# A change to a kernel

A Trainium2 kernel in Tile. Each change is traced through the code before it is run; then its result is given, and at the end why.

## The inputs

From the reference program:

~~~python
D_MODEL = 1024
BATCH = 1
SEQ = 512
DEPTH = 1
CTX_LEN = 256
GRID_W = 64
CHUNK = 64
EPS = 1e-6
RET_HEADS = 4
RET_DK = 256
RET_DV = 512
RET_QK = RET_HEADS * RET_DK
RET_V = RET_HEADS * RET_DV
ROPE_THETA = 10000.0
ROPE_FREQS = RET_DK // 4
SSD_INNER = 2 * D_MODEL
SSD_HEADDIM = 64
SSD_HEADS = SSD_INNER // SSD_HEADDIM
SSD_GROUPS = 8
SSD_HPG = SSD_HEADS // SSD_GROUPS
SSD_STATE = 128
SSD_BC = SSD_GROUPS * SSD_STATE
SSD_CONV_W = 5
SSD_CONV_DIM = SSD_INNER + 2 * SSD_BC
SSD_NORM_GROUP = SSD_INNER // SSD_GROUPS
N_BRANCH = 2
IN_SIZES = (RET_QK, RET_QK, RET_V, RET_V, SSD_INNER, SSD_CONV_DIM, 2 * SSD_HEADS, N_BRANCH * D_MODEL)
IN_OFFSETS = tuple(int(o) for o in np.cumsum(IN_SIZES)[:-1])
IN_DIM = int(sum(IN_SIZES))
kernel_name = 'hybrid_retention_ssd_dit_layer'
_first_inputs = setup_inputs
~~~

The reference program's inputs, by name, type and shape:

~~~text
x: float32 [1, 512, 1024]
c: float32 [1, 1024]
ctx: float32 [1, 256, 1024]
c_ctx: float32 [1024]
w_mod: float32 [1, 1024, 3072]
b_mod: float32 [1, 3072]
norm_pre_w: float32 [1, 1024]
norm_post_w: float32 [1, 1024]
w_in: float32 [1, 1024, 14400]
ret_decay: float32 [1, 2, 4]
ret_gn_w: float32 [1, 2048]
ssd_conv_w: float32 [1, 5, 4096]
ssd_conv_b: float32 [1, 4096]
ssd_dt_bias: float32 [1, 2, 32]
ssd_a_log: float32 [1, 2, 32]
ssd_D: float32 [1, 32]
ssd_norm_w: float32 [1, 2048]
w_ret_o: float32 [1, 2048, 1024]
w_ssd_o: float32 [1, 2048, 1024]
w_out: float32 [1, 1024, 1024]
~~~

## The kernel

This version passes the check below. Parts that the changes do not touch are left out, as marked.

~~~python
from contextlib import ExitStack
import concourse.bass as bass
import concourse.tile as tile
from concourse import mybir
from concourse._compat import with_exitstack
F32 = mybir.dt.float32
F32R = mybir.dt.float32r
U32 = mybir.dt.uint32
AF = mybir.ActivationFunctionType
ALU = mybir.AluOpType
P = 128
D = 1024
KT = 8
LT = 512
LC = 256
NT = LT + LC
EPS = 1e-6
PADW = 776
CONVW = 772
UNIT = 1024
V_C = 0
V_BSH = V_C + 16
V_BSC = V_BSH + 8
V_NPRE = V_BSC + 8
V_GN = V_NPRE + 8
V_CW = V_GN + 16
V_CB = V_CW + 160
V_D = V_CB + 32
V_SN = V_D + 16
V_DTB = V_SN + 16
# ... lines 31 to 44 left out
def bc(ap, axis, n):
    shape = list(ap.shape)
    return ap.unsqueeze(axis).broadcast_to(shape[:axis] + [n] + shape[axis:])
def rev(ap):
    (ps, pn), (s, n) = list(ap.ap)
    return bass.AP(tensor=ap.tensor, offset=ap.offset + (n - 1) * s, ap=[[ps, pn], [-s, n]])
@with_exitstack
def hybrid_layer_kernel(ctx: ExitStack, tc: tile.TileContext, x, xc, vec, tab, msk, w_mod, bgate, npost,
                        w_q, w_k, w_v, w_g, w_z, w_xs, w_b, w_c, w_dt, w_gt, w_ro, w_so, w_out, w_gate, out):
    nc = tc.nc
    PS = bass.MemoryType.PSUM
# ... lines 56 to 62 stand in the diff
    nc.sync.dma_start(vt, vec)
    ident = ct([P, P], "ident")
    nc.sync.dma_start(ident, tab[:, T_ID:T_ID + P])
    nhalf = ct([P, 1], "nhalf")
    nc.gpsimd.memset(nhalf, -0.5)
    onesq = ct([P, P], "onesq")
    nc.gpsimd.memset(onesq, 1.0)
    wtok = ct([P, 6, 64], "wtok")
    ctok = ct([P, 2, 6, 64], "ctok")
    csil = ct([P, 16], "csil")
    etb = ct([P, 64, 4], "etb")
    nc.vector.tensor_scalar(vt[:, V_GN:V_GN + 16], vt[:, V_GN:V_GN + 16], 0.5, None, ALU.mult)
    nc.vector.tensor_scalar(vt[:, V_D:V_D + 16], vt[:, V_D:V_D + 16], 4.0, None, ALU.mult)
    shifts = ct([P, KT, 2], "shifts")
    scales = ct([P, KT, 2], "scales")
    rows_d = dp.tile([32, 4, 512], F32, name="rows_d", tag="rows_d")
    tot_d = dp.tile([64, 4], F32, name="tot_d", tag="tot_d")
    u_d = [[dp.tile([P, 512], F32, name=f"u{b}_{i}_d", tag=f"u{b}_{i}_d") for i in range(16)] for b in range(2)]
    ssq_d = dp.tile([8, LT], F32, name="ssq_d", tag="ssq_d")
    rst_d = dp.tile([8, LT], F32, name="rst_d", tag="rst_d")
    def col(i):
        return vt[:, i:i + 1]
    hp = hstack.enter_context(tc.tile_pool(name="hp", bufs=1))
    hh = hp.tile([P, KT, NT], F32R, name="hh", tag="hh")
    hl = hp.tile([P, KT, NT], F32R, name="hl", tag="hl")
    def wunit(src, eng=None):
        raw = wp.tile([P, UNIT], F32, name="wraw", tag="wraw")
        nc.sync.dma_start(raw, src)
        hi = wp.tile([P, UNIT], F32R, name="whi", tag="whi")
        lo = wp.tile([P, UNIT], F32R, name="wlo", tag="wlo")
        nc.scalar.copy(hi, raw)
        (eng or nc.vector).tensor_tensor(lo, raw, hi.bitcast(F32), ALU.subtract)
        return hi, lo
    def mm3(ps, pairs):
        n = len(pairs)
        for i, (a, b) in enumerate(pairs):
            ah, al = a
            bh, bl = b
            nc.tensor.matmul(ps, ah, bh, start=(i == 0), stop=False)
            nc.tensor.matmul(ps, ah, bl, start=False, stop=False)
            nc.tensor.matmul(ps, al, bh, start=False, stop=(i == n - 1))
    def projw(w, n=P):
        hi, lo = w
        hv = hi.rearrange("p (k c) -> p k c", k=KT)
        lv = lo.rearrange("p (k c) -> p k c", k=KT)
        return [(hv[:, k, :n], lv[:, k, :n]) for k in range(KT)]
    def hsl(lo_t, n):
        return [(hh[:, k, lo_t:lo_t + n], hl[:, k, lo_t:lo_t + n]) for k in range(KT)]
    def proj(ps, wk, t0, n):
        mm3(ps, list(zip(wk, hsl(t0, n))))
    def split(hi, lo, src, eng=None):
        nc.scalar.copy(hi, src)
        (eng or nc.vector).tensor_tensor(lo, src, hi.bitcast(F32), ALU.subtract)
    def log1p_exp(pool, y, e, shape, tag):
        s = pool.tile(shape, F32, name=f"{tag}s", tag=f"{tag}s")
        s2 = pool.tile(shape, F32, name=f"{tag}s2", tag=f"{tag}s2")
        nc.vector.tensor_scalar(s2, e, 2.0, None, ALU.add)
        nc.vector.reciprocal(s, s2)
        nc.vector.tensor_tensor(s, s, e, ALU.mult)
        nc.vector.tensor_tensor(s2, s, s, ALU.mult)
        nc.vector.tensor_scalar(y, s2, 1.0 / 17.0, None, ALU.mult)
        for k in range(7, 0, -1):
            nc.vector.scalar_tensor_tensor(y, y, 1.0 / (2 * k + 1), s2, ALU.add, ALU.mult)
        nc.vector.scalar_tensor_tensor(y, y, 1.0, s, ALU.add, ALU.mult)
        nc.vector.tensor_scalar(y, y, 2.0, None, ALU.mult)
    def rstd(dst, src, scale, eps):
        nc.gpsimd.tensor_scalar(dst, src, scale, eps, ALU.mult, ALU.add)
        nc.gpsimd.tensor_tensor(dst, dst, nhalf.broadcast_to(list(dst.shape)), ALU.pow)
    with ExitStack() as st:
# ... lines 132 to 159 stand in the diff
                junk = px.tile([P, D], F32, name="junk", tag="junk")
                nc.scalar.activation(junk, xn[:, i, :], AF.Square, accum_out=ssq[:, i:i + 1])
            rstd(rs[:, t0:t0 + n], ssq[:, t0:t0 + n], 1.0 / D, EPS)
            for i in range(t0, t0 + n):
# ... lines 164 to 170 stand in the diff
                    nc.scalar.copy(xt[:, k, t0 * P:(t0 + n) * P], ps)
# ... lines 172 to 184 stand in the diff
        def modulate(j, t0, n):
            for k in range(KT):
                hf = xt[:, k, t0:t0 + n]
                hhk = hh[:, k, t0:t0 + n]
                nc.vector.tensor_scalar(hf, hf, scales[:, k, j:j + 1], shifts[:, k, j:j + 1], ALU.mult, ALU.add)
                nc.scalar.copy(hhk, hf)
                eng = nc.vector if k % 2 == 0 else nc.gpsimd
                eng.tensor_tensor(hl[:, k, t0:t0 + n], hf, hhk.bitcast(F32), ALU.subtract)
        modulate(0, 0, LT)
        rows(4, 2)
        turn(4, 2)
        modulate(1, LT, LC)
    with ExitStack() as st:
# ... lines 198 to 206 stand in the diff
        nc.sync.dma_start(delta, tab[:, T_DEL:T_DEL + 1408])
        lg = rc.tile([P, 8], F32, name="lg", tag="lg")
        la = rc.tile([P, 8], F32, name="la", tag="la")
        rd = vt[:, V_RD:V_RD + 8]
        nc.scalar.activation(la, rd, AF.Abs)
        nc.scalar.activation(la, la, AF.Exp, scale=-1.0)
# ... lines 213 to 223 left out
        def rope(ps, c, t_cos, t_sin, hi, lo):
            sw = r2.tile([P, LT], F32, name="sw", tag="sw")
            nc.scalar.copy(sw[0:64, :], ps[64:128, :])
            nc.scalar.copy(sw[64:128, :], ps[0:64, :])
            t1 = r2.tile([P, LT], F32, name="t1", tag="t1")
            if c == 0:
                cosb = bc(tb[:, t_cos:t_cos + 8], 2, 64)
                sinb = bc(tb[:, t_sin:t_sin + 8], 2, 64)
            else:
                cosb = bc(tb[:, t_cos:t_cos + 64], 1, 8)
                sinb = bc(tb[:, t_sin:t_sin + 64], 1, 8)
            v3 = lambda a: a.rearrange("p (r c) -> p r c", r=8)
            nc.vector.tensor_tensor(v3(t1), v3(ps), cosb, ALU.mult)
            nc.gpsimd.tensor_tensor(v3(sw), v3(sw), sinb, ALU.mult)
            nc.vector.tensor_tensor(t1, t1, sw, ALU.add)
            split(hi, lo, t1)
# ... lines 240 to 254 stand in the diff
                ws = [wunit(w_v[h * 2 + b, half]) for half in range(2)]
                wv = []
                for hi, lo in ws:
                    a = hi.rearrange("p (k c) -> p k c", k=4)
# ... lines 259 to 265 stand in the diff
                          vl[:, 2 * tp:2 * tp + 2, b * 256:(b + 1) * 256], ps)
        def strip(h):
            e1 = r1.tile([P, 1408], F32, name="strip", tag="strip")
            nc.vector.tensor_scalar(e1, delta, lg[:, h:h + 1], None, ALU.mult)
            nc.vector.scalar_tensor_tensor(e1, delta, nlg[:, 4 + h:5 + h], e1, ALU.mult, ALU.min)
            nc.scalar.activation(e1, e1, AF.Exp)
            ec = r1.tile([P, 2, LT], F32, name="ec", tag="ec")
            for j in range(2):
                a, b = 896 - 128 * j, 128 - 128 * j
# ... lines 275 to 284 stand in the diff
                a = r2.tile([P, LT], F32, name="a", tag="a")
                nc.vector.tensor_tensor(a, ps, dec, ALU.mult)
                ah = r2.tile([P, LT], F32R, name="ah", tag="ah")
                al = r2.tile([P, LT], F32R, name="al", tag="al")
                split(ah, al, a)
                aq.append((ah, al))
            def av(i):
                ah, al = aq[i]
                for j in range(4):
                    sl = slice(j * P, (j + 1) * P)
                    nc.tensor.matmul(py[j], ah[:, sl], vh[:, i, :], start=(i == 0), stop=False)
                    nc.tensor.matmul(py[j], ah[:, sl], vl[:, i, :], start=False, stop=False)
                    nc.tensor.matmul(py[j], al[:, sl], vh[:, i, :], start=False, stop=(i == 5))
# ... lines 298 to 302 left out
            return py
        def norm(py):
            yn = r1.tile([P, 4, 512], F32, name="yn", tag="yn")
            mv = r2.tile([P, 4, 2], F32, name="mv", tag="mv")
            rs = r2.tile([P, 4], F32, name="rsr", tag="rsr")
            for j in range(4):
                s6 = r2.tile([P, 6], F32, name="s6", tag="s6")
                nc.vector.bn_stats(s6, py[j])
                nc.vector.bn_aggr(mv[:, j, :], s6)
            nc.gpsimd.tensor_scalar(rs, mv[:, :, 1], EPS, None, ALU.add)
            nc.gpsimd.tensor_tensor(rs, rs, nhalf.broadcast_to([P, 4]), ALU.pow)
            for j in range(4):
                nc.vector.tensor_scalar(yn[:, j, :], py[j], mv[:, j, 0:1], rs[:, j:j + 1], ALU.subtract, ALU.mult)
            return yn
        def gproj(h):
# ... lines 318 to 324 stand in the diff
                nc.vector.scalar_tensor_tensor(g2[:, d, :], th, 1.0, ps, ALU.add, ALU.mult)
# ... lines 326 to 332 stand in the diff
                nc.vector.scalar_tensor_tensor(u, ps, col(V_GN + h * 4 + d), g2[:, d, :], ALU.mult, ALU.mult)
                nc.sync.dma_start(u_d[0][h * 4 + d], u)
        def stepsizes():
            sp = st.enter_context(tc.tile_pool(name="sp", bufs=1))
# ... lines 337 to 347 stand in the diff
            nc.scalar.activation(e, u, AF.Abs, bias=col(V_DTB))
            nc.scalar.activation(e, e, AF.Exp, scale=-1.0)
            nc.vector.tensor_scalar(u, u, col(V_DTB), 0.0, ALU.add, ALU.max)
            dt = t("dt")
# ... lines 352 to 354 left out
            nc.scalar.activation(av, col(V_AL), AF.Exp)
# ... lines 356 to 361 left out
            fwd = (slice(0, 32), slice(64, 96))
            bwd = (slice(32, 64), slice(96, 128))
# ... lines 364 to 377 left out
            for half in range(2):
                n = 3 - 2 * half
                f, b = fwd[half], bwd[half]
# ... lines 381 to 395 left out
            ec = t("ecum")
            nc.vector.tensor_tensor(v6(ec), v6(cum), bc(start, 2, 64), ALU.add)
            nc.scalar.activation(ec, ec, AF.Exp)
            rest = t("rest")
            nc.vector.tensor_tensor(v6(rest), bc(tot, 2, 64), v6(cum), ALU.subtract)
            ew = t("ew")
            nc.vector.tensor_tensor(v6(ew), v6(rest), bc(toend, 2, 64), ALU.add)
# ... lines 403 to 408 left out
            nc.scalar.activation(ne, ln, AF.Exp, scale=-1.0)
# ... lines 410 to 420 left out
            for i, src in ((0, cum), (2, ec)):
                for d in range(2):
                    nc.sync.dma_start(rows_d[:, i + d, 0:384], src[d * 32:d * 32 + 32, :])
                    nc.sync.dma_start(rows_d[:, i + d, 384:512], src[64 + d * 32:64 + d * 32 + 32, 0:128])
            nc.sync.dma_start(tot_d[:, 0:3], et[0:64, :])
            nc.sync.dma_start(tot_d[:, 3:4], et[64:128, 0:1])
# ... lines 427 to 433 stand in the diff
                pv = ps.rearrange("p w (s c) -> p s w c", s=2)
                if i == 0:
                    nc.scalar.copy(view(wtok), pv)
                else:
                    near = i == 1
                    for d in range(2):
                        half = (0 if near else 1) if d == 0 else (1 if near else 0)
                        nc.scalar.copy(view(ctok[:, half])[:, :, :, d * 32:d * 32 + 32], pv[:, :, :, d * 32:d * 32 + 32])
            yield
        qkv(0)
        steps = stepsizes()
        for h in range(4):
            e1, ec = strip(h)
            py = attention(h, e1, ec)
            g2 = gproj(h)
            yn = norm(py)
            if h < 3:
                qkv(h + 1)
# ... lines 452 to 465 stand in the diff
        rawc = s1.tile([P, 516], F32, name="rawc", tag="rawc")
        for r in raws:
            nc.gpsimd.memset(r[:, 0:2], 0.0)
            nc.gpsimd.memset(r[:, 514:518], 0.0)
            nc.gpsimd.memset(r[:, 774:776], 0.0)
        nc.gpsimd.memset(rawc[:, 0:2], 0.0)
        nc.gpsimd.memset(rawc[:, 514:516], 0.0)
# ... lines 473 to 485 stand in the diff
                raw = rawc
                n = LT
            nc.scalar.copy(raw[:, 2:514], ps)
            acc = s2.tile([P, CONVW], F32, name="cacc", tag="cacc")[:, :n]
            w0 = V_CW + ctile * 5
            nc.vector.tensor_scalar(acc, raw[:, 0:n], col(w0), col(V_CB + ctile), ALU.mult, ALU.add)
            for i in range(1, 5):
                nc.vector.scalar_tensor_tensor(acc, raw[:, i:i + n], col(w0 + i), acc, ALU.mult, ALU.add)
            th = s1.tile([P, CONVW], F32, name="cth", tag="cth")[:, :n]
# ... lines 495 to 504 stand in the diff
                yield
            conv_tile(w_b[g], 16 + g, b2, True)
            yield
            conv_tile(w_c[g], 24 + g, c2, False)
# ... lines 509 to 527 stand in the diff
                if i < 4:
                    nc.scalar.copy(xtok[:, i, :], pt[:, 0:2, :].rearrange("p a b -> p (a b)"))
                v = s3.tile([P, 2, 4, 64], F32, name="vw", tag="vw")
                dirs = {0: slice(0, 1), 3: slice(1, 2)}.get(i, slice(0, 2))
                nd = dirs.stop - dirs.start
                w = wtok[:, i, :].rearrange("p (d h) -> p d h", d=2)[:, dirs, 4 * g:4 * g + 4]
                xv = pt[:, 0:2, :].rearrange("p a (b c) -> p (a b) c", c=64)
                nc.vector.tensor_tensor(v[:, dirs], bc(xv, 1, nd), bc(w, 3, 64), ALU.mult)
                vw[i] = v
            sts = [s1.tile([P, 512], F32, name=f"st{i}", tag=f"st{i}") for i in range(4)]
# ... lines 538 to 544 stand in the diff
                    sv = lambda s: s[:, d * 256:(d + 1) * 256].rearrange("p (h c) -> p h c", h=4)
                    nc.gpsimd.tensor_tensor(sv(sts[i + 1]), sv(sts[i]), bc(etv[:, d, 4 * g:4 * g + 4, j], 2, 64), ALU.mult)
# ... lines 547 to 558 stand in the diff
                h = 4 * g + i
                rows = s2.tile([P, 4, 512], F32, name="rows", tag="rows")
                nc.sync.dma_start(rows, rows_d[h].partition_broadcast(P))
                es = []
                for d in range(2):
                    e = s2.tile([P, LT], F32, name=f"e{d}", tag=f"e{d}")
                    cb = ctok[:, :, 0:4, d * 32 + h].rearrange("p s c -> p c s")
                    nc.gpsimd.tensor_tensor(v64(e), v64(rows[:, d, :]), bc(cb, 3, 64), ALU.add)
                    es.append(e)
                wgt = es[0]
                nc.vector.copy_predicated(wgt, maskL, es[1])
# ... lines 570 to 572 left out
                for d in range(2):
                    c = s2.tile([P, LT], F32, name=f"cd{d}", tag=f"cd{d}")
                    nc.gpsimd.tensor_tensor(c, c2, rows[:, 2 + d, :], ALU.mult)
                    cd.append(c)
                ready[i] = (wgt, cd)
            def outputs(i):
                wgt, cd = ready.pop(i)
                pr, q0, x0 = i // 2, 64 * (i % 2), i * 64
                for c in range(4):
                    sl = slice(c * P, (c + 1) * P)
                    o = py[pr][q0:q0 + 64, sl]
                    nc.tensor.matmul(o, sts[c][:, x0:x0 + 64], cd[0][:, sl], start=True, stop=False)
                    nc.tensor.matmul(o, sts[3 - c][:, 256 + x0:256 + x0 + 64], cd[1][:, sl], start=False, stop=False)
                    nc.tensor.matmul(o, xtok[:, c, x0:x0 + 64], wgt[:, sl], start=False, stop=True)
# ... lines 587 to 593 stand in the diff
            tokens(0)
            tokens(3)
            scores()
            weights(0)
            yield
# ... lines 599 to 602 left out
            yield
            step(1)
            step(2)
            yield
# ... lines 607 to 610 left out
            yield
            outputs(2)
            yield
            outputs(3)
            ys = s1.tile([P, 2, LT], F32, name="ys", tag="ys")
            sq = [s2.tile([P, LT], F32, name=f"cd{j}", tag=f"cd{j}") for j in range(2)]
            for j in range(2):
                d4 = col(V_D + 2 * g + j)
                nc.vector.scalar_tensor_tensor(ys[:, j, :], x2[:, j, 0:LT], d4, py[j], ALU.mult, ALU.add)
                nc.vector.tensor_tensor(ys[:, j, :], ys[:, j, :], z2[:, j, :], ALU.mult)
# ... lines 621 to 761 stand in the diff
def _layout(i):
    import numpy as np
    f = np.float32
    a = {k: np.asarray(v) for k, v in i.items()}
    def stat(w, n=P):
        k, m = w.shape
        return np.ascontiguousarray(w.reshape(k // P, P, m // n, n).transpose(2, 1, 0, 3)).reshape(m // n, P, -1)
    def chan(v):
        return v.reshape(-1, P).T
    def rep(v, n=P):
        return np.broadcast_to(v.reshape(1, -1), (n, v.size))
    w = a["w_in"][0]
    o = np.cumsum([0, 1024, 1024, 2048, 2048, 2048, 4096, 64, 2048])
    wq, wk, wv, wg, wz, wxbc, wdt, wgt = (w[:, o[j]:o[j + 1]] for j in range(8))
    r = {"x": a["x"][0], "xc": a["ctx"][0]}
    for n, m in (("w_q", wq), ("w_k", wk), ("w_g", wg), ("w_z", wz), ("w_xs", wxbc[:, :2048]),
                 ("w_b", wxbc[:, 2048:3072]), ("w_c", wxbc[:, 3072:]), ("w_gt", wgt)):
        r[n] = stat(m)
    wd = np.zeros((P, KT, P), f)
    wd[:, :, :64] = wdt.reshape(KT, P, 64).transpose(1, 0, 2)
    r["w_dt"] = wd.reshape(P, UNIT)
    r["w_v"] = wv.reshape(2, 4, P, 8, 256).transpose(3, 0, 2, 1, 4).reshape(8, 2, P, UNIT)
# ... lines 784 to 790 stand in the diff
    r["npost"] = a["norm_post_w"][0]
    v = np.zeros((P, V_N), f)
    v[:, V_C:V_C + 16:2] = chan(a["c"][0])
    v[:, V_C + 1:V_C + 16:2] = chan(a["c_ctx"])
    v[:, V_BSH:V_BSH + 8] = chan(bm[:1024])
    v[:, V_BSC:V_BSC + 8] = chan(bm[1024:2048])
    v[:, V_NPRE:V_NPRE + 8] = chan(a["norm_pre_w"][0])
    v[:, V_GN:V_GN + 16] = chan(a["ret_gn_w"][0])
    v[:, V_CW:V_CW + 160] = a["ssd_conv_w"][0].reshape(5, 32, P).transpose(2, 1, 0).reshape(P, 160)
    v[:, V_CB:V_CB + 32] = chan(a["ssd_conv_b"][0])
    v[:, V_D:V_D + 16] = chan(np.repeat(a["ssd_D"][0], 64))
    v[:, V_SN:V_SN + 16] = chan(a["ssd_norm_w"][0])
    v[:, V_DTB] = np.tile(a["ssd_dt_bias"][0].reshape(-1), 2)
    v[:, V_AL] = np.tile(a["ssd_a_log"][0].reshape(-1), 2)
    v[:, V_RD:V_RD + 8] = rep(a["ret_decay"][0].reshape(-1))
# ... lines 806 to 809 left out
    for ax, n in ((0, 8), (1, 64)):
        ang = (np.arange(n, dtype=f)[None, :] * np.tile(inv, 2)[:, None]).astype(np.float64)
        for qk, s in ((0, 1.0 / 16.0), (1, 1.0)):
            c0 = ((T_QC0, T_QC1), (T_KC0, T_KC1))[qk][ax]
            s0 = ((T_QS0, T_QS1), (T_KS0, T_KS1))[qk][ax]
            t[:, c0:c0 + n] = np.cos(ang).astype(f) * f(s)
# ... lines 816 to 821 left out
def kernel(**inputs):
# ... lines 823 to 828 left out
    for name in _NAMES:
        a = _np.ascontiguousarray(laid[name])
        arrays[f"in_{name}_dram"] = a
        args.append(nc.dram_tensor(f"in_{name}_dram", a.shape, mybir.dt.from_np(a.dtype), kind="ExternalInput").ap())
    for j, (shape, dtype) in enumerate(_OUTS):
        args.append(nc.dram_tensor(f"out_{j}_dram", shape, mybir.dt.from_np(_np.dtype(dtype)), kind="ExternalOutput").ap())
# ... lines 835 to 837 left out
    return r.results[0]["out_0_dram"].reshape(1, 512, 1024)
~~~

## The check

Each version is built for the chip and then run in the instruction-level simulator with its race detector on. The run must end, and the outputs must be finite and agree with the reference within bounds. A version can fail by a data race, a semaphore race, a deadlock, NaN or inf, wrong values, a read of memory that it has not written, or a refusal by the build. The simulator fills memory that was never written with NaN and refuses most reads of bytes that still belong to an earlier tile. Tile gives a tile its slot at its first write; tiles of one tag take their slots in the order in which the code first writes them, while other ready work may be reordered; a deadlock over slots is found when the kernel is built.

## Change 1, to the kernel above

~~~diff
--- before.py
+++ after.py
@@ -56,7 +56,12 @@
     cp = ctx.enter_context(tc.tile_pool(name="cp", bufs=1))
     wp = ctx.enter_context(tc.tile_pool(name="wp", bufs=3))
     dp = ctx.enter_context(tc.tile_pool(name="dp", bufs=1, space=bass.MemoryType.DRAM))
+    pp = ctx.enter_context(tc.tile_pool(name="pp", bufs=4, space=PS))
     hstack = ctx.enter_context(ExitStack())
+    def bank(shape=(P, 512)):
+        return pp.tile(list(shape), F32, name="pj", tag="pj")
+    def bank2(shape=(P, 512)):
+        return pp.tile(list(shape), F32, name="pb", tag="pb")
     def ct(shape, name, dt=F32):
         return cp.tile(shape, dt, name=name, tag=name)
     vt = ct([P, V_N], "vt")
@@ -132,28 +137,23 @@
         p0 = st.enter_context(tc.tile_pool(name="p0", bufs=1))
         pw = st.enter_context(tc.tile_pool(name="pw", bufs=3))
         px = st.enter_context(tc.tile_pool(name="px", bufs=3))
-        pm = st.enter_context(tc.tile_pool(name="pm", bufs=2, space=PS))
-        pt = st.enter_context(tc.tile_pool(name="pt", bufs=2, space=PS))
-        ptx = st.enter_context(tc.tile_pool(name="ptx", bufs=4, space=PS))
         th = p0.tile([P, 16], F32, name="csth", tag="csth")
         nc.scalar.activation(th, vt[:, V_C:V_C + 16], AF.Tanh, scale=0.5)
         nc.vector.scalar_tensor_tensor(csil, th, 1.0, vt[:, V_C:V_C + 16], ALU.add, ALU.mult)
         nc.vector.tensor_scalar(csil, csil, 0.5, None, ALU.mult)
-        modrow = p0.tile([2, 2 * D], F32, name="modrow", tag="modrow")
+        modrow = p0.tile([P, 2, 512], F32, name="modrow", tag="modrow")
         xn = p0.tile([P, 6, D], F32, name="xn", tag="xn")
         xt = p0.tile([P, KT, NT], F32, name="xt", tag="xt")
         ssq = p0.tile([P, 6], F32, name="ssq", tag="ssq")
         rs = p0.tile([P, 6], F32, name="rs", tag="rs")
-        def modblock(b):
-            ps = pm.tile([2, 512], F32, name="pmod", tag="pmod")
-            for half in range(2):
-                wt = pw.tile([P, 4, 512], F32, name="wmod", tag="wmod")
-                nc.sync.dma_start(wt, w_mod[b, half])
-                for k in range(4):
-                    kk = half * 4 + k
-                    nc.tensor.matmul(ps, csil[:, 2 * kk:2 * kk + 2], wt[:, k, :],
-                                     start=(kk == 0), stop=(kk == KT - 1))
-            nc.scalar.copy(modrow[:, b * 512:(b + 1) * 512], ps)
+        pmod = [bank2() for _ in range(2)]
+        def modk(k):
+            wt = pw.tile([P, 4, 512], F32, name="wmod", tag="wmod")
+            nc.sync.dma_start(wt, w_mod[k])
+            for b in range(4):
+                q0 = 64 * (b % 2)
+                nc.tensor.matmul(pmod[b // 2][q0:q0 + 2, :], csil[:, 2 * k:2 * k + 2], wt[:, b, :],
+                                 start=(k == 0), stop=(k == KT - 1))
         def rows(t0, n):
             for i in range(t0, t0 + n):
                 nc.sync.dma_start(xn[:, i, :], x[i * P:(i + 1) * P, :] if i < 4 else xc[(i - 4) * P:(i - 3) * P, :])
@@ -164,7 +164,7 @@
                 nc.vector.tensor_scalar(xn[:, i, :], xn[:, i, :], rs[:, i:i + 1], None, ALU.mult)
         def turn(t0, n):
             for k in range(KT):
-                ps = ptx.tile([P, n * P], F32, name="ptx", tag="ptx")
+                ps = bank([P, n * P])
                 for i in range(n):
                     nc.tensor.transpose(ps[:, i * P:(i + 1) * P], xn[:, t0 + i, k * P:(k + 1) * P], ident)
                 if k % 2:
@@ -172,13 +172,19 @@
                 else:
                     nc.vector.tensor_copy(xt[:, k, t0 * P:(t0 + n) * P], ps)
         rows(0, 4)
-        modblock(0)
+        for k in range(3):
+            modk(k)
         turn(0, 4)
-        for b in range(1, 4):
-            modblock(b)
-        pmt = pt.tile([P, 16, 2], F32, name="pmt", tag="pmt")
+        for k in range(3, KT):
+            modk(k)
+        pmt = bank([P, 16, 2])
+        for b in range(4):
+            q0 = 64 * (b % 2)
+            (nc.vector.tensor_copy if b % 2 else nc.scalar.copy)(modrow[q0:q0 + 2, b // 2, :], pmod[b // 2][q0:q0 + 2, :])
         for i in range(16):
-            nc.tensor.transpose(pmt[:, i, :], modrow[:, i * P:(i + 1) * P], ident[:2, :2])
+            b, c0 = i // 4, (i % 4) * P
+            q0 = 64 * (b % 2)
+            nc.tensor.transpose(pmt[:, i, :], modrow[q0:q0 + 2, b // 2, c0:c0 + P], ident[q0:q0 + 2, q0:q0 + 2])
         nc.vector.tensor_tensor(shifts, pmt[:, 0:8, :], bc(vt[:, V_BSH:V_BSH + 8], 2, 2), ALU.add)
         nc.vector.tensor_tensor(scales, pmt[:, 8:16, :], bc(vt[:, V_BSC:V_BSC + 8], 2, 2), ALU.add)
         nc.vector.scalar_tensor_tensor(scales, scales, 1.0, bc(vt[:, V_NPRE:V_NPRE + 8], 2, 2), ALU.add, ALU.mult)
@@ -198,9 +204,6 @@
         rc = st.enter_context(tc.tile_pool(name="rc", bufs=1))
         r1 = st.enter_context(tc.tile_pool(name="r1", bufs=1))
         r2 = st.enter_context(tc.tile_pool(name="r2", bufs=2))
-        pj = st.enter_context(tc.tile_pool(name="pjr", bufs=2, space=PS))
-        pss = st.enter_context(tc.tile_pool(name="pss", bufs=2, space=PS))
-        pav = st.enter_context(tc.tile_pool(name="pav", bufs=4, space=PS))
         tb = rc.tile([P, T_ID], F32, name="tb", tag="tb")
         nc.sync.dma_start(tb, tab[:, 0:T_ID])
         delta = rc.tile([P, 1408], F32, name="delta", tag="delta")
@@ -240,15 +243,15 @@
         def qkv(h):
             for c in range(2):
                 wk = projw(wunit(w_q[h * 2 + c]))
-                ps = pj.tile([P, LT], F32, name="pj", tag="pj")
+                ps = bank()
                 proj(ps, wk, 0, LT)
                 rope(ps, c, (T_QC0, T_QC1)[c], (T_QS0, T_QS1)[c], qh[:, c, :], ql[:, c, :])
             for c in range(2):
                 wk = projw(wunit(w_k[h * 2 + c]))
-                ps = pj.tile([P, LT], F32, name="pj", tag="pj")
+                ps = bank()
                 proj(ps, wk, 0, LT)
                 rope(ps, c, (T_KC0, T_KC1)[c], (T_KS0, T_KS1)[c], kh[:, c, 0:LT], kl[:, c, 0:LT])
-                ps = pj.tile([P, LC], F32, name="pj", tag="pj")
+                ps = bank([P, LC])
                 proj(ps, wk, LT, LC)
                 split(kh[:, c, LT:], kl[:, c, LT:], ps)
             for b in range(2):
@@ -259,7 +262,7 @@
                     l = lo.rearrange("p (k c) -> p k c", k=4)
                     wv += [(a[:, k, :], l[:, k, :]) for k in range(4)]
                 for tp in range(3):
-                    ps = pj.tile([P, 2, 256], F32, name="pj", tag="pj")
+                    ps = bank([P, 2, 256])
                     for j in range(2):
                         mm3(ps[:, j, :], list(zip(hsl((2 * tp + j) * P, P), wv)))
                     split(vh[:, 2 * tp:2 * tp + 2, b * 256:(b + 1) * 256],
@@ -275,10 +278,10 @@
                 nc.gpsimd.tensor_tensor(ec[:, j, :], e1[:, a:a + LT], e1[:, b:b + LT], ALU.add)
             return e1, ec
         def attention(h, e1, ec):
-            py = [pav.tile([P, 512], F32, name="pav", tag="pav") for _ in range(4)]
+            py = [bank2() for _ in range(4)]
             aq = []
             def scores(i):
-                ps = pss.tile([P, LT], F32, name="pss", tag="pss")
+                ps = bank()
                 sl = slice(i * P, (i + 1) * P)
                 mm3(ps, [((kh[:, c, sl], kl[:, c, sl]), (qh[:, c, :], ql[:, c, :])) for c in range(2)])
                 dec = e1[:, 640 - 128 * i:640 - 128 * i + LT] if i < 4 else ec[:, i - 4, :]
@@ -318,7 +321,7 @@
             g2 = r1.tile([P, 4, LT], F32, name="g2", tag="g2")
             for d in range(4):
                 wk = projw(wunit(w_g[h * 4 + d]))
-                ps = pj.tile([P, LT], F32, name="pj", tag="pj")
+                ps = bank()
                 proj(ps, wk, 0, LT)
                 th = r2.tile([P, LT], F32, name="gth", tag="sw")
                 nc.scalar.activation(th, ps, AF.Tanh, scale=0.5)
@@ -326,7 +329,7 @@
             return g2
         def finish(h, yn, g2):
             for d in range(4):
-                ps = pss.tile([P, LT], F32, name="pss", tag="pss")
+                ps = bank()
                 for j in range(4):
                     nc.tensor.transpose(ps[:, j * P:(j + 1) * P], yn[:, j, d * P:(d + 1) * P], ident)
                 u = r2.tile([P, LT], F32, name="u", tag="t1")
@@ -337,11 +340,11 @@
             t = lambda n, w=384: sp.tile([P, w], F32, name=n, tag=n)
             wk = projw(wunit(w_dt), 64)
             u = t("dtu")
-            ps = pj.tile([64, LT], F32, name="pj", tag="pj")
+            ps = bank([64, LT])
             proj(ps, wk, 0, LT)
             nc.scalar.copy(u[0:64, :], ps[:, 0:384])
             nc.scalar.copy(u[64:128, 0:128], ps[:, 384:512])
-            ps = pj.tile([64, LC], F32, name="pj", tag="pj")
+            ps = bank([64, LC])
             proj(ps, wk, LT, LC)
             nc.scalar.copy(u[64:128, 128:384], ps)
             e = t("dte")
@@ -427,7 +430,7 @@
             nc.sync.dma_start(etb, tot_d[:, :].partition_broadcast(P))
             yield
             for i, src in enumerate((ew, ln, far)):
-                ps = pj.tile([P, 3, P], F32, name="pj", tag="pj")
+                ps = bank([P, 3, P])
                 for w in range(3):
                     nc.tensor.transpose(ps[:, w, :], src[:, w * P:(w + 1) * P], ident)
                 view = lambda ap: ap.rearrange("p (s w) c -> p s w c", s=2)
@@ -452,14 +455,14 @@
             if h < 2:
                 next(steps)
             finish(h, yn, g2)
+    fstack = ctx.enter_context(ExitStack())
     with ExitStack() as st:
         s1 = st.enter_context(tc.tile_pool(name="s1", bufs=1))
         s2 = st.enter_context(tc.tile_pool(name="s2", bufs=2))
         s3 = st.enter_context(tc.tile_pool(name="s3", bufs=3))
-        pj = st.enter_context(tc.tile_pool(name="pjs", bufs=3, space=PS))
-        ptr = st.enter_context(tc.tile_pool(name="ptr", bufs=1, space=PS))
-        pus = st.enter_context(tc.tile_pool(name="pus", bufs=2, space=PS))
-        pyy = st.enter_context(tc.tile_pool(name="pyy", bufs=2, space=PS))
+        sA = st.enter_context(tc.tile_pool(name="sA", bufs=1))
+        sbx = st.enter_context(ExitStack())
+        sB = sbx.enter_context(tc.tile_pool(name="sB", bufs=1, side="right"))
         maskL = s1.tile([P, 512], U32, name="maskL", tag="maskL")
         nc.sync.dma_start(maskL, msk)
         raws = [s1.tile([P, PADW], F32, name=f"raw{i}", tag=f"raw{i}") for i in range(2)]
@@ -473,13 +476,13 @@
         nraw = [0]
         def conv_tile(src, ctile, dst, both):
             wk = projw(wunit(src))
-            ps = pj.tile([P, LT], F32, name="pj", tag="pj")
+            ps = bank()
             proj(ps, wk, 0, LT)
             if both:
                 raw = raws[nraw[0] % 2]
                 nraw[0] += 1
                 n = CONVW
-                pc = pj.tile([P, LC], F32, name="pj", tag="pj")
+                pc = bank([P, LC])
                 proj(pc, wk, LT, LC)
                 nc.scalar.copy(raw[:, 518:774], pc)
             else:
@@ -495,10 +498,11 @@
             nc.scalar.activation(th, acc, AF.Tanh, scale=0.5)
             nc.vector.scalar_tensor_tensor(dst, th, 1.0, acc, ALU.add, ALU.mult)
         def group_proj(g, res):
-            x2 = s2.tile([P, 2, CONVW], F32, name="x2", tag="x2")
-            b2 = s2.tile([P, CONVW], F32, name="b2", tag="b2")
-            c2 = s2.tile([P, LT], F32, name="c2", tag="c2")
-            z2 = s2.tile([P, 2, LT], F32, name="z2", tag="z2")
+            sg = sA if g % 2 else sB
+            x2 = sg.tile([P, 2, CONVW], F32, name="x2", tag="x2")
+            b2 = sg.tile([P, CONVW], F32, name="b2", tag="b2")
+            c2 = sg.tile([P, LT], F32, name="c2", tag="c2")
+            z2 = sg.tile([P, 2, LT], F32, name="z2", tag="z2")
             res += [x2, b2, c2, z2]
             for j in range(2):
                 conv_tile(w_xs[2 * g + j], 2 * g + j, x2[:, j, :], True)
@@ -509,19 +513,20 @@
             yield
             for j in range(2):
                 wk = projw(wunit(w_z[2 * g + j]))
-                ps = pj.tile([P, LT], F32, name="pj", tag="pj")
+                ps = bank()
                 proj(ps, wk, 0, LT)
                 th = s1.tile([P, CONVW], F32, name="cth", tag="cth")[:, :LT]
                 nc.scalar.activation(th, ps, AF.Tanh, scale=0.5)
                 nc.vector.scalar_tensor_tensor(z2[:, j, :], th, 1.0, ps, ALU.add, ALU.mult)
                 yield
+        late = []
         def group_scan(g, x2, b2, c2, z2):
             xtok = s1.tile([P, 4, 256], F32, name="xtok", tag="xtok")
             btok = s1.tile([P, 6, P], F32, name="btok", tag="btok")
             vw = {}
             def tokens(i):
                 c0 = i * P if i < 4 else 516 + (i - 4) * P
-                pt = ptr.tile([P, 3, P], F32, name="ptr", tag="ptr")
+                pt = bank([P, 3, P])
                 for j, s in enumerate((x2[:, 0, :], x2[:, 1, :], b2)):
                     nc.tensor.transpose(pt[:, j, :], s[:, c0:c0 + P], ident)
                 nc.scalar.copy(btok[:, i, :], pt[:, 2, :])
@@ -538,7 +543,7 @@
             etv = etb.rearrange("p (d h) c -> p d h c", d=2)
             def step(i):
                 f, b = i, 3 - i
-                pu = pus.tile([P, 512], F32, name="pu", tag="pu")
+                pu = bank()
                 nc.tensor.matmul(pu[:, 0:256], btok[:, f, :], vw[f][:, 0].rearrange("p h c -> p (h c)"), start=True, stop=True)
                 nc.tensor.matmul(pu[:, 256:512], btok[:, b, :], vw[b][:, 1].rearrange("p h c -> p (h c)"), start=True, stop=True)
                 for d, j in ((0, f), (1, b)):
@@ -547,12 +552,12 @@
                 nc.vector.tensor_tensor(sts[i + 1], sts[i + 1], pu, ALU.add)
             psc = []
             def scores():
-                ps = pus.tile([P, 4, P], F32, name="pu", tag="pu")
+                ps = bank2([P, 4, P])
                 for c in range(4):
                     sl = slice(c * P, (c + 1) * P)
                     nc.tensor.matmul(ps[:, c, :], b2[:, sl], c2[:, sl], start=True, stop=True)
                 psc.append(ps)
-            py = [pyy.tile([P, LT], F32, name="py", tag="py") for _ in range(2)]
+            py = [bank2() for _ in range(2)]
             v64 = lambda ap: ap.rearrange("p (c s t) -> p c s t", s=2, t=64)
             ready = {}
             def weights(i):
@@ -587,7 +592,9 @@
             tokens(4)
             tokens(5)
             yield
-            pu = pus.tile([P, 512], F32, name="pu", tag="pu")
+            while late:
+                late.pop()()
+            pu = bank()
             for i in (4, 5):
                 nc.tensor.matmul(pu, btok[:, i, :], vw[i].rearrange("p d h c -> p (d h c)"), start=(i == 4), stop=(i == 5))
             nc.scalar.copy(sts[0], pu)
@@ -621,141 +628,151 @@
                 nc.scalar.activation(sq[j], ys[:, j, :], AF.Square)
                 nc.sync.dma_start(u_d[1][2 * g + j], ys[:, j, :])
             nc.gpsimd.tensor_tensor(sq[0], sq[0], sq[1], ALU.add)
-            yield
-            pq = pus.tile([1, 512], F32, name="pu", tag="pu")
-            nc.tensor.matmul(pq, onesq[:, 0:1], sq[0], start=True, stop=True)
-            rs = s1.tile([1, LT], F32, name="rss", tag="rss")
-            nc.scalar.copy(rs, pq)
-            nc.sync.dma_start(ssq_d[g:g + 1, :], rs)
+            def total():
+                pq = bank([1, 512])
+                nc.tensor.matmul(pq, onesq[:, 0:1], sq[0], start=True, stop=True)
+                rs = s1.tile([1, LT], F32, name="rss", tag="rss")
+                nc.scalar.copy(rs, pq)
+                nc.sync.dma_start(ssq_d[g:g + 1, :], rs)
+            late.append(total)
             yield
         def drain(it):
             for _ in it:
                 pass
+        def gates(b, dst):
+            for d in range(KT):
+                wk = projw(wunit(w_gt[b * KT + d]))
+                ps = bank()
+                proj(ps, wk, 0, LT)
+                nc.scalar.activation(dst[:, d, :], ps, AF.Tanh, scale=0.5)
+                yield
+        def together(*its):
+            live = list(its)
+            done = object()
+            while live:
+                live = [i for i in live if next(i, done) is not done]
         cur = []
         drain(group_proj(0, cur))
         for g in range(8):
             nxt = []
-            pg = group_proj(g + 1, nxt) if g < 7 else iter(())
-            sg = group_scan(g, *cur)
-            done = object()
-            while True:
-                a = next(sg, done)
-                b = next(pg, done)
-                if a is done and b is done:
-                    break
+            if g < 7:
+                beside = group_proj(g + 1, nxt)
+            else:
+                sbx.close()
+                fr = fstack.enter_context(tc.tile_pool(name="fr", bufs=1, side="right"))
+                gr = fr.tile([P, KT, LT], F32, name="gr", tag="gr")
+                beside = gates(0, gr)
+            together(group_scan(g, *cur), beside)
             cur = nxt
-    with ExitStack() as st:
-        fp = st.enter_context(tc.tile_pool(name="fp", bufs=1, side="right"))
-        f2 = st.enter_context(tc.tile_pool(name="f2", bufs=2, side="right"))
-        pj = st.enter_context(tc.tile_pool(name="pjg", bufs=3, space=PS))
-        po = st.enter_context(tc.tile_pool(name="po", bufs=5, space=PS))
-        gth = fp.tile([P, 2, KT, LT], F32, name="gth_all", tag="gth_all")
-        sst = fp.tile([P, 32], F32, name="sst", tag="sst")
-        def gates(b):
-            for d in range(KT):
-                wk = projw(wunit(w_gt[b * KT + d]))
-                ps = pj.tile([P, LT], F32, name="pj", tag="pj")
-                proj(ps, wk, 0, LT)
-                nc.scalar.activation(gth[:, b, d, :], ps, AF.Tanh, scale=0.5)
-        def load_u(b):
-            us = []
-            for i in range(16):
-                raw = f2.tile([P, LT], F32, name="uraw", tag="uraw")
-                nc.sync.dma_start(raw, u_d[b][i])
+        late.pop()()
+    fp = fstack.enter_context(tc.tile_pool(name="fp", bufs=1, side="right"))
+    f2 = fstack.enter_context(tc.tile_pool(name="f2", bufs=2, side="right"))
+    gs = fp.tile([P, KT, LT], F32, name="gs", tag="gs")
+    sst = fp.tile([P, 32], F32, name="sst", tag="sst")
+    def pair_of(i, pool, shape=(P, 2, LT)):
+        return [pool.tile(list(shape), F32R, name=f"{n}{i}", tag=f"{n}{i}") for n in ("uh", "ul")]
+    def load_u(b, slots):
+        us = []
+        for i in range(16):
+            raw = f2.tile([P, LT], F32, name="uraw", tag="uraw")
+            nc.sync.dma_start(raw, u_d[b][i])
+            if i % 2 == 0:
+                uh, ul = slots(i // 2)
+            if b == 1:
                 if i % 2 == 0:
-                    if b == 1:
-                        rsb = f2.tile([P, LT], F32, name="rsb", tag="rsb")
-                        nc.sync.dma_start(rsb, rst_d[i // 2].partition_broadcast(P))
-                    uh = fp.tile([P, 2, LT], F32R, name=f"uh{i // 2}", tag=f"uh{i // 2}")
-                    ul = fp.tile([P, 2, LT], F32R, name=f"ul{i // 2}", tag=f"ul{i // 2}")
-                if b == 1:
-                    nc.vector.scalar_tensor_tensor(raw, raw, col(V_SN + i), rsb, ALU.mult, ALU.mult)
-                split(uh[:, i % 2, :], ul[:, i % 2, :], raw)
-                us.append((uh[:, i % 2, :], ul[:, i % 2, :]))
-            return us
-        def project(wsrc, d, us):
-            wk = projw(wunit(wsrc[d, 0])) + projw(wunit(wsrc[d, 1]))
-            ps = pj.tile([P, LT], F32, name="pj", tag="pj")
-            mm3(ps, list(zip(wk, us)))
-            return ps
-        tok = lambda t: t[:, :].rearrange("g (c p) -> p (g c)", p=P)
-        us = load_u(0)
-        gates(0)
-        nc.sync.dma_start(sst, tok(ssq_d))
-        rstd(sst, sst, 1.0 / 256.0, 256.0 * EPS)
-        nc.sync.dma_start(tok(rst_d), sst)
-        for d in range(KT):
-            ps = project(w_ro, d, us)
-            nc.vector.scalar_tensor_tensor(gth[:, 0, d, :], gth[:, 0, d, :], 1.0, ps, ALU.add, ALU.mult)
-        us = load_u(1)
-        gates(1)
-        hstack.close()
-        f1 = st.enter_context(tc.tile_pool(name="f1", bufs=1))
-        mh = f1.tile([P, KT, LT], F32R, name="mh", tag="mh")
-        ml = f1.tile([P, KT, LT], F32R, name="ml", tag="ml")
-        gbc = f1.tile([P, D], F32, name="gbc", tag="gbc")
-        nbc = f1.tile([P, D], F32, name="nbc", tag="nbc")
-        for d in range(KT):
-            ps = project(w_so, d, us)
-            t = f2.tile([P, LT], F32, name="uraw", tag="uraw")
-            nc.vector.scalar_tensor_tensor(t, gth[:, 1, d, :], 1.0, ps, ALU.add, ALU.mult)
-            nc.vector.tensor_tensor(t, t, gth[:, 0, d, :], ALU.add)
-            split(mh[:, d, :], ml[:, d, :], t)
-            raw = wp.tile([P, D], F32, name="wraw", tag="wraw")
-            nc.sync.dma_start(raw, w_gate[d])
-            if d == 0:
-                nc.vector.tensor_scalar(gbc, raw, csil[:, 0:1], None, ALU.mult)
-            else:
-                nc.vector.scalar_tensor_tensor(gbc, raw, csil[:, 2 * d:2 * d + 1], gbc, ALU.mult, ALU.add)
-        nc.sync.dma_start(nbc[0:1, :], bgate)
-        nc.vector.tensor_tensor(gbc[0:1, :], gbc[0:1, :], nbc[0:1, :], ALU.add)
-        nc.sync.dma_start(nbc, npost.partition_broadcast(P))
-        wo = []
-        for k in range(KT):
-            raw = wp.tile([P, UNIT], F32, name="wraw", tag="wraw")
-            nc.sync.dma_start(raw, w_out[k])
-            woh = fp.tile([P, D], F32R, name=f"uh{k}", tag=f"uh{k}")
-            wol = fp.tile([P, D], F32R, name=f"ul{k}", tag=f"ul{k}")
-            split(woh, wol, raw)
-            wo.append((woh, wol))
+                    rsb = f2.tile([P, LT], F32, name="rsb", tag="rsb")
+                    nc.sync.dma_start(rsb, rst_d[i // 2].partition_broadcast(P))
+                nc.vector.scalar_tensor_tensor(raw, raw, col(V_SN + i), rsb, ALU.mult, ALU.mult)
+            split(uh[:, i % 2, :], ul[:, i % 2, :], raw)
+            us.append((uh[:, i % 2, :], ul[:, i % 2, :]))
+        return us
+    def project(wsrc, d, us):
+        wk = projw(wunit(wsrc[d, 0])) + projw(wunit(wsrc[d, 1]))
+        ps = bank()
+        mm3(ps, list(zip(wk, us)))
+        return ps
+    tok = lambda t: t[:, :].rearrange("g (c p) -> p (g c)", p=P)
+    us = load_u(0, lambda i: pair_of(i, fp))
+    drain(gates(1, gs))
+    nc.sync.dma_start(sst, tok(ssq_d))
+    rstd(sst, sst, 1.0 / 256.0, 256.0 * EPS)
+    nc.sync.dma_start(tok(rst_d), sst)
+    hstack.close()
+    f1 = fstack.enter_context(tc.tile_pool(name="f1", bufs=1))
+    for d in range(KT):
+        ps = project(w_ro, d, us)
+        nc.vector.scalar_tensor_tensor(gr[:, d, :], gr[:, d, :], 1.0, ps, ALU.add, ALU.mult)
+        if d == 0:
+            nus = load_u(1, lambda i: pair_of(i, f1) if i < 6 else pair_of(i - 6, fp))
+    us = nus
+    mg = []
+    for j in range(4):
+        mg.append(pair_of(2 + j, fp))
+    mg = [(h[:, i, :], l[:, i, :]) for h, l in mg for i in range(2)]
+    gbc = fp.tile([P, D], F32, name="gbc", tag="uh6")
+    nbc = fp.tile([P, D], F32, name="nbc", tag="ul6")
+    for d in range(KT):
+        ps = project(w_so, d, us)
+        t = f2.tile([P, LT], F32, name="uraw", tag="uraw")
+        nc.vector.scalar_tensor_tensor(t, gs[:, d, :], 1.0, ps, ALU.add, ALU.mult)
+        nc.vector.tensor_tensor(t, t, gr[:, d, :], ALU.add)
+        split(mg[d][0], mg[d][1], t)
+        raw = wp.tile([P, D], F32, name="wraw", tag="wraw")
+        nc.sync.dma_start(raw, w_gate[d])
+        if d == 0:
+            nc.vector.tensor_scalar(gbc, raw, csil[:, 0:1], None, ALU.mult)
+        else:
+            nc.vector.scalar_tensor_tensor(gbc, raw, csil[:, 2 * d:2 * d + 1], gbc, ALU.mult, ALU.add)
+    nc.sync.dma_start(nbc[0:1, :], bgate)
+    nc.vector.tensor_tensor(gbc[0:1, :], gbc[0:1, :], nbc[0:1, :], ALU.add)
+    nc.sync.dma_start(nbc, npost.partition_broadcast(P))
+    wo = []
+    for k in range(KT):
+        raw = wp.tile([P, UNIT], F32, name="wraw", tag="wraw")
+        nc.sync.dma_start(raw, w_out[k])
+        pool, i = ((fp, 7), (f1, 0), (f1, 1), (f1, 2), (f1, 3), (f1, 4), (f1, 5), (fp, 0))[k]
+        w = pair_of(i, pool, (P, D))
+        split(w[0], w[1], raw)
+        wo.append(w)
+    for e in range(2):
+        ec = slice(e * 512, (e + 1) * 512)
+        ps = bank()
+        nc.tensor.matmul(ps, onesq, gbc[:, ec], start=True, stop=True)
+        nc.vector.tensor_tensor(nbc[:, ec], nbc[:, ec], ps, ALU.mult)
+    def products(pss, i, k, es):
+        sl = slice(i * P, (i + 1) * P)
+        for e in es:
+            ec = slice(e * 512, (e + 1) * 512)
+            for j, (a, b) in enumerate(((0, 0), (1, 0), (0, 1))):
+                nc.tensor.matmul(pss[e], mg[k][a][:, sl], wo[k][b][:, ec], start=(k == 0 and j == 0),
+                                 stop=(k == KT - 1 and j == 2))
+    def finish_rows(i, pss):
+        sl = slice(i * P, (i + 1) * P)
+        xr = gs[:, 2 * i:2 * i + 2, :].rearrange("p a b -> p (a b)")
+        nc.sync.dma_start(xr, x[sl, :])
+        sq = f2.tile([P, 4], F32, name="osq", tag="osq")
+        o = gr[:, 2 * i:2 * i + 2, :].rearrange("p a b -> p (a b)")
+        for e in range(2):
+            nc.scalar.activation(o[:, e * 512:(e + 1) * 512], pss[e], AF.Square, accum_out=sq[:, e:e + 1])
+        nc.vector.tensor_tensor(sq[:, 2:3], sq[:, 0:1], sq[:, 1:2], ALU.add)
+        rstd(sq[:, 3:4], sq[:, 2:3], 1.0 / D, 4.0 * EPS)
         for e in range(2):
             ec = slice(e * 512, (e + 1) * 512)
-            ps = po.tile([P, 512], F32, name="po", tag="po")
-            nc.tensor.matmul(ps, onesq, gbc[:, ec], start=True, stop=True)
-            nc.vector.tensor_tensor(nbc[:, ec], nbc[:, ec], ps, ALU.mult)
-        def products(pss, i, k):
-            sl = slice(i * P, (i + 1) * P)
-            for e in range(2):
-                ec = slice(e * 512, (e + 1) * 512)
-                for j, (a, b) in enumerate(((mh, 0), (ml, 0), (mh, 1))):
-                    nc.tensor.matmul(pss[e], a[:, k, sl], wo[k][b][:, ec], start=(k == 0 and j == 0),
-                                     stop=(k == KT - 1 and j == 2))
-        def finish_rows(i, pss):
-            sl = slice(i * P, (i + 1) * P)
-            xt = gth[:, 1, 2 * i:2 * i + 2, :].rearrange("p a b -> p (a b)")
-            nc.sync.dma_start(xt, x[sl, :])
-            sq = f2.tile([P, 4], F32, name="osq", tag="osq")
-            o = gth[:, 0, 2 * i:2 * i + 2, :].rearrange("p a b -> p (a b)")
-            for e in range(2):
-                nc.scalar.activation(o[:, e * 512:(e + 1) * 512], pss[e], AF.Square, accum_out=sq[:, e:e + 1])
-            nc.vector.tensor_tensor(sq[:, 2:3], sq[:, 0:1], sq[:, 1:2], ALU.add)
-            rstd(sq[:, 3:4], sq[:, 2:3], 1.0 / D, 4.0 * EPS)
-            for e in range(2):
-                ec = slice(e * 512, (e + 1) * 512)
-                nc.vector.scalar_tensor_tensor(o[:, ec], pss[e], sq[:, 3:4], nbc[:, ec], ALU.mult, ALU.mult)
-                nc.vector.tensor_tensor(o[:, ec], o[:, ec], xt[:, ec], ALU.add)
-                nc.sync.dma_start(out[sl, ec], o[:, ec])
-        pair = [[po.tile([P, 512], F32, name="po", tag="po") for _ in range(2)] for _ in range(2)]
-        for k in range(KT):
-            for i in range(2):
-                products(pair[i], i, k)
+            nc.vector.scalar_tensor_tensor(o[:, ec], pss[e], sq[:, 3:4], nbc[:, ec], ALU.mult, ALU.mult)
+            nc.vector.tensor_tensor(o[:, ec], o[:, ec], xr[:, ec], ALU.add)
+            nc.sync.dma_start(out[sl, ec], o[:, ec])
+    two = [[bank2() for _ in range(2)] for _ in range(2)]
+    for k in range(KT):
         for i in range(2):
-            finish_rows(i, pair[i])
-        for i in range(2, 4):
-            pss = [po.tile([P, 512], F32, name="po", tag="po") for _ in range(2)]
+            products(two[i], i, k, (0, 1))
+    for i in range(2):
+        finish_rows(i, two[i])
+    for i in range(2, 4):
+        pss = [bank() for _ in range(2)]
+        for e in range(2):
             for k in range(KT):
-                products(pss, i, k)
-            finish_rows(i, pss)
+                products(pss, i, k, (e,))
+        finish_rows(i, pss)
 _NAMES = ["x", "xc", "vec", "tab", "msk", "w_mod", "bgate", "npost", "w_q", "w_k", "w_v", "w_g", "w_z", "w_xs",
           "w_b", "w_c", "w_dt", "w_gt", "w_ro", "w_so", "w_out", "w_gate"]
 _OUTS = [((512, 1024), "float32")]
@@ -784,7 +801,7 @@
     for n, s in (("w_ro", "w_ret_o"), ("w_so", "w_ssd_o")):
         r[n] = stat(a[s][0]).reshape(8, P, 2, UNIT).transpose(0, 2, 1, 3)
     r["w_out"] = a["w_out"][0].reshape(KT, P, D)
-    r["w_mod"] = a["w_mod"][0].reshape(2, 4, P, 6, 512).transpose(3, 0, 2, 1, 4)[:4]
+    r["w_mod"] = a["w_mod"][0][:, :2048].reshape(KT, P, 4, 512)
     r["w_gate"] = a["w_mod"][0][:, 2048:].reshape(KT, P, D)
     bm = a["b_mod"][0]
     r["bgate"] = bm[None, 2048:]
~~~

### Trace

1. Hunks in order.
 - Pool `pp` (PSUM, `bufs=4`), tags `pj` and `pb`, replaces all per-phase PSUM pools.
 - Phase 0: `modrow` becomes `[P, 2, 512]`; `modk` accumulates four blocks in two `pb` tiles at partitions 0 and 64; 16 transposes into `pmt` read partitions 0 or 64.
 - Retention: only PSUM sources change.
 - SSD: `x2/b2/c2/z2` move to `sA`/`sB`; the sum of squares becomes the deferred `total()`; `gates(0, gr)` runs beside group 7.
 - Final phase: `gr`, `gs`, `pair_of` in `fp` and `f1`, a second load inside the `w_ro` loop, new `mg`/`wo` placement.
 - Layout: `w_mod` is `(8, 128, 4, 512)`.

2. PSUM capacity. Two tags times four slots is 8 banks of 2 KiB, which is all of PSUM. The largest shape, `[P, 512]` F32, is one bank. The total fits exactly, and no other PSUM pool remains.

3. `pb` demand. Phase 0 uses two, attention four, each SSD group three (`ps` in `scores`, then `py`), the end four (`two`). Attention of head 1 needs head 0's `py` released; `norm(py)` reads it last. For SSD, group g+1's scores take the fourth slot, and its `py` tiles wait for group g's `ys` reads, which do not depend on g+1. No cycle.

4. `pj` demand. `conv_tile` holds `ps` and `pc`, two of four; beside it the scan holds one `pt` or `pu`. Every holder's evacuation is a plain ACT or DVE read. `pss` at the end holds two. No cycle.

5. `modk` values. The layout gives `w_mod[k][p, b, c] = w[128k+p, 512b+c]`. `csil[:, 2k:2k+2]` holds rows 128k to 128k+127 for both conditions. First trip k=0, b=0..3: outputs `pmod[0][0:2]`, `pmod[0][64:66]`, `pmod[1][0:2]`, `pmod[1][64:66]`, each with start. Does the start at partition 64 clear the group at 0 in the same bank? The Trainium skill's PSUM page limits the clear to the bank's quadrants written: quadrants 0 and 2 are separate. At k=3 all add; at k=7 all stop. These matmuls use K=128, so they share one row tile and differ only in column tile, which may share a bank. Closed.

6. `modrow` copies. b=0 by ACT and b=1 by DVE read one bank in different quadrants at the same partitions as written. The transposes read only partitions q0, q0+1, all written. Index check: i=5 gives b=1, c0=128, source column 640 = 5·128. i=15 gives b=3, c0=384, column 1920. `ident[64:66, 64:66]` is a 2×2 identity on the same partitions as its data. Values are right if each transpose lands intact.

7. Do these transposes share a bank safely? The output is `pmt[:, i, :]`, one bank, all 128 partitions, two columns each. The contraction rows come from where the operands start in SBUF:
 - i=0..3: partitions 0:2, row tile 0
 - i=4..7: partitions 64:66, row tile 64
 - i=8..11: row tile 0
 - i=12..15: row tile 64
 With K=2 each instruction occupies a small row tile, not the whole array. The old code read `modrow[:, ...]` with `ident[:2, :2]`, always row tile 0, so this crossing is new. At i=3 to 4, 7 to 8 and 11 to 12, consecutive TensorE writes come from different row tiles into one bank and the same quadrants.

8. Does anything order those pairs? Both are on TensorE, so Tile gives queue order only; different columns of `pmt` carry no data dependency and no semaphore. The PSUM page of the Trainium skill states that different row tiles may not access one bank at the same time and that software must synchronise them; measured, such writes collide, silently wrong at one or two columns. The TensorE page has matmuls of distinct row groups overlapping, starting about 4 ns apart. Completing in program order does not keep them from overlapping. No instruction on another engine stands between i=3 and i=4: all four copies precede the loop. The scheduler could place other TensorE work between them, but nothing demands it, and intervening work would not be a wait. The suspicion stays open as a bank conflict.

9. SSD pools. Group g uses `sA` if odd, else `sB`; each is one slot, matching two slots of the old `s2`. At g=7, `cur` lies in `sA`; `sbx.close()` drops `sB`, last used by group 6, whose scan is already emitted. `gr` (16384 bytes) replaces 15408 bytes, growth 976. Main sums: `cp` about 8.1 kB, `wp` 36864, `hp` 49152, `s1` about 35 kB, `s2` about 39 kB, `s3` 6144, `sA` 15408, `gr` 16384: about 206 kB against about 212,800 bytes.

10. Deferred `total()`. It reads group g's `sq[0]`, a `cd0` slot. Group g+1 pops it after its first `yield`, before `tokens(0)` and `weights(0)`, so before new `cd0` writers. `rs` and `sq` are closure names of that generator. The last is called by `late.pop()()` inside the `with`, while `s1` and `s2` exist. `ssq_d` rows 0..7 are complete before `tok(ssq_d)` is read. Closed.

11. Final phase space. Right side: `gr` 16384, `gs` 16384, sixteen 4096-byte pair tiles 65536, `f2` about 8.4 kB. Left: `hp` 49152, then `f1` with 12 tiles, 49152. With `wp` and `cp`, about 201 kB. Fits.

12. Slot cycle in `load_u(1)`? It is emitted after d=0, and its pairs 6 and 7 reuse `fp` `uh0/ul0/uh1/ul1`, still read by `w_ro` d=1..7. The blocked items are splits of i=12..15 and their `uraw` buffers. The d=1..7 trips need `wraw/whi/wlo`, `pj` and `gr`, none held by those splits; that ready work may be scheduled ahead. The old pairs are then released. No cycle.

13. Later tags. `mg` takes `fp` 2..5 and `gbc`/`nbc` take `uh6`/`ul6`, all free after `w_ro` d=7. `wo` takes `fp` 7, `f1` 0..5 and `fp` 0, the last holding `nus` pair 6, released after `w_so` d=7. Each is 4096 bytes. `mg[k][a][:, sl]` yields `[P, 128]` as required. `gs` and `gr` reuse in `finish_rows` follows their last reads, seen through tile dependencies.

14. Weighing. Arithmetic, pools and slot order close. One place does not: the `pmt` transposes alternate row tiles 0 and 64 into one bank with queue order alone. It stands early, in phase 0, before any other candidate. The forecast is a PSUM bank conflict there; the doubt is whether the detector sees overlap between such short transposes.

Verdict before the run: it fails with a data race (chance of passing: 36 in 100).

### Result

The version failed with a data race.

~~~text
PsumBankConflict: PSUM bank conflict (core 0): PE WRITE(pj_257) and the earlier PE WRITE(pj_257) both use PSUM bank 4, partitions 0-31, and nothing orders them: the earlier instruction is PE instruction #68 and engine PE is only synchronized with PE instructions through #62. PSUM collision: two Tensor Engine matmuls from different row tiles (stationary operands at SBUF partitions 0 and 64, tiling mode 32x128) write the same PSUM bank quadrant (partitions 0-127 and 0-127) without ordering. The PE array runs different row tiles of one tiling mode concurrently; on trn2 this is NRT error 1004 (PSUM_COLLISION) at 4 or more fp32 columns per matmul and silently wrong sums at 1-2 columns.
Prior Instruction I-265 :  PE Matmult out=[dt.float32@pj_257_set+6:[[32, 128], [1, 2]]] in=[dt.float32@ident_68_set:[[128, 2], [1, 2]], dt.float32@modrow_136_set+384:[[1024, 2], [1, 128]]] start_tensor_calc=True stop_tensor_calc=True is_transpose=True tile_size=(32, 128) tile_position=(0, 0) 
Current Instruction I-266 :  PE Matmult wait:S[DVE_49]>=14 out=[dt.float32@pj_257_set+8:[[32, 128], [1, 2]]] in=[dt.float32@ident_68_set+8256:[[128, 2], [1, 2]], dt.float32@modrow_136_set+65536:[[1024, 2], [1, 128]]] start_tensor_calc=True stop_tensor_calc=True is_transpose=True tile_size=(32, 128) tile_position=(64, 0) 
~~~

## Trying a fix

Steps 7 and 8 found this fault. `I-265` is i=3: output offset 6, `modrow` offset 384, row tile 0. `I-266` is i=4: output offset 8, `modrow` offset 65536 = 64·1024, `ident` offset 8256 = 64·128 + 64, row tile 64. Both write bank 4.

~~~diff
--- before.py
+++ after.py
@@ -142,5 +142,5 @@
         nc.vector.scalar_tensor_tensor(csil, th, 1.0, vt[:, V_C:V_C + 16], ALU.add, ALU.mult)
         nc.vector.tensor_scalar(csil, csil, 0.5, None, ALU.mult)
-        modrow = p0.tile([P, 2, 512], F32, name="modrow", tag="modrow")
+        modrow = p0.tile([2, 2 * D], F32, name="modrow", tag="modrow")
         xn = p0.tile([P, 6, D], F32, name="xn", tag="xn")
         xt = p0.tile([P, KT, NT], F32, name="xt", tag="xt")
@@ -181,9 +181,7 @@
         for b in range(4):
             q0 = 64 * (b % 2)
-            (nc.vector.tensor_copy if b % 2 else nc.scalar.copy)(modrow[q0:q0 + 2, b // 2, :], pmod[b // 2][q0:q0 + 2, :])
+            (nc.scalar.copy if b % 2 else nc.vector.tensor_copy)(modrow[:, b * 512:(b + 1) * 512], pmod[b // 2][q0:q0 + 2, :])
         for i in range(16):
-            b, c0 = i // 4, (i % 4) * P
-            q0 = 64 * (b % 2)
-            nc.tensor.transpose(pmt[:, i, :], modrow[q0:q0 + 2, b // 2, c0:c0 + P], ident[q0:q0 + 2, q0:q0 + 2])
+            nc.tensor.transpose(pmt[:, i, :], modrow[:, i * P:(i + 1) * P], ident[:2, :2])
         nc.vector.tensor_tensor(shifts, pmt[:, 0:8, :], bc(vt[:, V_BSH:V_BSH + 8], 2, 2), ALU.add)
         nc.vector.tensor_tensor(scales, pmt[:, 8:16, :], bc(vt[:, V_BSC:V_BSC + 8], 2, 2), ALU.add)
~~~

All 16 transposes now read partitions 0:2, so one row tile writes `pmt`. The shift from partitions 64:66 to 0:2 falls to ScalarE copies, as `rope` already does with `ps[64:128, :]`. `modrow` grows from 4096 to 8192 bytes per partition, its size before the change, and phase 0 has room. The shared PSUM pool and paired accumulators stay. The remaining risk is a later fault hidden by this early stop, in the space totals or the slot reuse of the final phase. Chance of passing: 75 in 100.

The patched version passed the check.

The run confirms that the simulator finds no conflict once every `pmt` transpose reads partitions 0:2, and that the space totals and the final phase's slot reuse pass the check; the patched version was not run on a chip. The patch cures the fault. It gives up the split layout of `modrow` at partitions 0 and 64, while the paired `pmod` accumulators and the shared PSUM pool stay. The patch's two hunks, with three places changed, were tested only together.

## Why change 1 failed

The deciding rule is in the message and on the PSUM page of the Trainium skill: different row tiles of one tiling mode may not write one bank × quadrant at the same time, and software must order them. Before the change every transpose into `pmt` read partitions 0:2 with `ident[:2, :2]`, so one row tile wrote `pmt`. A chip could be harmed: for such writes that page measured silently wrong sums at 1-2 columns, this loop's width.

The trace in hindsight. The forecast was right. Steps 7 and 8 decided it: the row tiles at 0 and 64, the crossing at i=3 to 4, and queue order alone.

Step 10 has the order right: the lines run `tokens(4)`, `tokens(5)`, `yield`, `late.pop()()`, and then `tokens(0)`, `tokens(3)`, `scores()`, `weights(0)`. Step 10 is false in calling `rs` a closure name: `total()` assigns `rs` itself, and of the two names only `sq` comes from the enclosing generator.

Step 3 overstates one wait: once group g's scores bank is released, one of group g+1's two `py` tiles can take it. Its conclusion that there is no cycle stands.

The result settles step 14's doubt whether the detector sees such short transposes. The sums of steps 9 and 11 rest in one place on a left-out line: `V_N`, the width of `vt`. The failing version stopped in phase 0; the patched version, which keeps the later phases as changed, ran to its end and passed.

To carry over. When a change moves small TensorE operands to another start partition, check whether any two matmuls or transposes of one tiling mode with no wait or explicit drain ordering them, adjacent in the code or not, write one PSUM bank and quadrant from different row tiles; queue order does not keep them apart.
